# A change to a kernel

A Trainium2 kernel in Tile. Each change is traced through the code before it is run; then its result is given, and at the end why.

## The inputs

From the reference program:

~~~python
D_MODEL = 1024
BATCH = 1
SEQ = 512
DEPTH = 2
GRID_W = 64
CTX_LEN = 256
EPS = 1e-6
CONV_DIM = 512
CONV_K = 31
MLSTM_HEADS = 4
MLSTM_DIM = 1024
MLSTM_HEAD_DIM = MLSTM_DIM // MLSTM_HEADS
MLSTM_CHUNK = 64
M_INIT = -1e30
ATTN_HEADS = 8
ATTN_KV_HEADS = 2
ATTN_GROUP = ATTN_HEADS // ATTN_KV_HEADS
ATTN_HEAD_DIM = 64
ATTN_DIM = ATTN_HEADS * ATTN_HEAD_DIM
KV_DIM = ATTN_KV_HEADS * ATTN_HEAD_DIM
Q_BLOCK = 128
ROPE_THETA = 10000.0
D_FF = 2816
FFN_CONV_K = 3
N_BRANCH = 3
IN_SIZES = (2 * CONV_DIM, 3 * MLSTM_DIM, MLSTM_DIM, 4 * MLSTM_HEADS, ATTN_DIM, KV_DIM, KV_DIM, N_BRANCH * D_MODEL)
N_IN = sum(IN_SIZES)
kernel_name = "hybrid_conv_mlstm_gqa_prefix_dit_block"
_drawn_inputs = setup_inputs
def setup_inputs(seed: int = 0) -> dict:
    key = jax.random.key(seed)
    ks = jax.random.split(key, 32)
    f32 = jnp.float32
    D = D_MODEL
    L = DEPTH
    def nrm(i, shape, scale):
        return jax.random.normal(ks[i], shape, f32) * scale
    fb = jnp.linspace(3.0, 6.0, MLSTM_HEADS, dtype=f32)
    zh = jnp.zeros((MLSTM_HEADS,), f32)
    gate_base = jnp.concatenate([zh, fb, zh, fb])
    return {
        "x": nrm(0, (BATCH, SEQ, D), 1.0),
        "c": nrm(1, (BATCH, D), 1.0),
        "ctx": nrm(2, (BATCH, CTX_LEN, D), 1.0),
        "c_ctx": nrm(3, (D,), 1.0),
        "ada_w": nrm(4, (L, D, 6 * D), 0.5 * D ** -0.5),
        "ada_b": nrm(5, (L, 6 * D), 0.02),
        "norm1_w": 1.0 + nrm(6, (L, D), 0.02),
        "norm2_w": 1.0 + nrm(7, (L, D), 0.02),
        "w_in": nrm(8, (L, D, N_IN), D ** -0.5),
        "branch_gate_b": nrm(9, (L, N_BRANCH * D), 0.02),
        "conv_dw_w": nrm(10, (L, CONV_K, CONV_DIM), CONV_K ** -0.5),
        "conv_dw_b": nrm(11, (L, CONV_DIM), 0.02),
        "conv_ln_w": 1.0 + nrm(12, (L, CONV_DIM), 0.02),
        "conv_ln_b": nrm(13, (L, CONV_DIM), 0.02),
        "w_conv_out": nrm(14, (L, CONV_DIM, D), CONV_DIM ** -0.5),
        "mlstm_gate_b": gate_base + nrm(15, (L, 4 * MLSTM_HEADS), 0.1),
        "mlstm_norm_w": 1.0 + nrm(16, (L, MLSTM_DIM), 0.02),
        "w_mlstm_out": nrm(17, (L, MLSTM_DIM, D), MLSTM_DIM ** -0.5),
        "q_norm_w": 1.0 + nrm(18, (L, ATTN_HEAD_DIM), 0.02),
        "k_norm_w": 1.0 + nrm(19, (L, ATTN_HEAD_DIM), 0.02),
        "w_attn_out": nrm(20, (L, ATTN_DIM, D), ATTN_DIM ** -0.5),
        "w_out": nrm(21, (L, D, D), D ** -0.5),
        "ffn_w_up": nrm(22, (L, D, 2 * D_FF), D ** -0.5),
        "ffn_conv_w": nrm(23, (L, FFN_CONV_K, 2 * D_FF), FFN_CONV_K ** -0.5),
        "ffn_conv_b": nrm(24, (L, 2 * D_FF), 0.02),
        "ffn_w_down": nrm(25, (L, D_FF, D), D_FF ** -0.5),
    }
def setup_inputs(seed=0):
    import zlib
    import numpy as np
    out = dict(_drawn_inputs(seed))
    spreads = {}
    factors = {'norm1_w': 7.08,
     'norm2_w': 6.32,
     'branch_gate_b': 8.0,
     'conv_dw_b': 8.0,
     'conv_ln_w': 8.0,
     'conv_ln_b': 8.0,
     'mlstm_norm_w': 8.0,
     'q_norm_w': 8.0,
     'k_norm_w': 8.0,
     'ffn_conv_b': 6.809}
    for name, (base, spread) in spreads.items():
        noise = np.random.default_rng([zlib.crc32(name.encode()), seed]).standard_normal(out[name].shape)
        drawn = base * np.exp(spread * noise) if base else spread * noise
        out[name] = jnp.asarray(drawn.astype(out[name].dtype))
    for name, factor in factors.items():
        out[name] = (out[name] * factor).astype(out[name].dtype)
    return out
~~~

## The kernel

This version passes the check below. Parts that the changes do not touch are left out, as marked.

~~~python
from collections import deque
from contextlib import ExitStack
import numpy as np
import concourse.bass as bass
import concourse.tile as tile
from concourse import mybir
F32 = mybir.dt.float32
F32R = mybir.dt.float32r
AF = mybir.ActivationFunctionType
ALU = mybir.AluOpType
AX = mybir.AxisListType
PSUM = bass.MemoryType.PSUM
DRAM = bass.MemoryType.DRAM
D = 1024
KC = D // 128
L = 512
C = 256
T = L + C
# ... lines 19 to 32 left out
NEG = -1e30
O_CONV, O_Q, O_K, O_V, O_O = 0, 1024, 2048, 3072, 4096
O_G, O_AQ, O_AK, O_AV, O_BG = 5120, 5136, 5648, 5776, 5904
UNIT = 4
BLOCKS = (1400, 1368)
# ... lines 38 to 51 stand in the diff
ENGINES = {mybir.EngineType.PE, mybir.EngineType.DVE, mybir.EngineType.Activation, mybir.EngineType.Pool,
           mybir.EngineType.SP}
def span(a, n=128):
    return tuple(range(a, a + n))
def ffn_order(opt):
    out, waiting, i = [], None, 0
    groups = opt["fgroups"]
    for g, n in enumerate(groups):
        for j in range(n):
            if g < len(groups) - 1 and j == min(opt["skew"], n - 1) and waiting:
                out.append(waiting)
                waiting = None
            out.append(("up", i + j, 1))
        if waiting:
            out.append(waiting)
        waiting = ("down", i, n)
        i += n
    return out + [waiting]
PARS = dict(n1=(0, 8), adab=(8, 48), n2=(56, 8), cb=(64, 4), gb=(68, 1), qw=(69, 1), kw=(70, 1), fw0=(71, 66), fb0=(137, 22),
            bg=(159, 24), cw=(183, 124), lnw=(307, 4), lnb=(311, 4), mnw=(315, 8), fw1=(323, 66), fb1=(389, 22))
NPAR, NPRE, NHALF = 411, 56, 159
def layout(inp):
# ... lines 74 to 76 left out
    arr["xt"] = np.ascontiguousarray(np.concatenate([x, ctx], 0).T.reshape(KC, 128, T))
    cc = np.zeros((128, KC, 2), np.float32)
    cc[:, :, 0] = f["c"][0].reshape(KC, 128).T
    cc[:, :, 1] = f["c_ctx"].reshape(KC, 128).T
# ... lines 81 to 87 left out
    for l in range(DEPTH):
        cols = lambda v: v.reshape(-1, 128).T
# ... lines 90 to 98 left out
        gb = np.zeros((128, 1), np.float32)
        for i, p in ((0, 0), (1, 64), (2, 32), (3, 96)):
            gb[p:p + 4, 0] = g[4 * i:4 * i + 4]
        put(l, "gb", gb)
# ... lines 103 to 128 left out
    cos, sin = np.cos(ang).T, np.sin(ang).T
# ... lines 130 to 152 left out
class Weights:
    def __init__(self, nc, dram, l, pool, more):
        self.next, self.shared, self.more = None, False, more
        self.nc, self.dram, self.l, self.pool = nc, dram, l, pool
        self.units = BLOCKS[l] // UNIT
        self.blocks, self.loaded, self.raws, self.parts = [], 0, {}, {}
    def load(self, upto):
        while self.loaded < min(upto, self.units):
            u = self.loaded
            self.raws[u] = self.more(u) if self.shared and u % 2 else \
                self.pool.tile([128, UNIT * 128], F32, tag="raw", bufs=RAW, name=f"raw{self.l}_{u}")
# ... lines 164 to 167 left out
    def split(self, upto):
        if self.next and upto > self.units:
            self.next.split(upto - self.units)
        for u in range(len(self.parts), min(upto, self.units)):
            self.load(u + 1)
            raw = self.raws.pop(u)
            hi = self.pool.tile([128, UNIT * 128], F32R, tag="wh", name=f"wh{self.l}_{u}")
            lo = self.pool.tile([128, UNIT * 128], F32R, tag="wl", name=f"wl{self.l}_{u}")
            self.nc.scalar.activation(out=hi, in_=raw, func=AF.Copy)
            eng = self.nc.vector if self.shared and u % 2 else self.nc.gpsimd
            eng.tensor_tensor(out=lo, in0=raw, in1=hi.bitcast(F32), op=ALU.subtract)
            self.parts[u] = hi, lo
    def take(self, *specs):
        u, j = divmod(len(self.blocks), UNIT)
        if j == 0:
            self.split(u + 1)
        if j <= 1 < j + len(specs):
            self.split(u + SPLITS + 1)
# ... lines 186 to 188 left out
        o = slice(j * 128, (j + len(specs)) * 128)
        return [part[:, o] for part in self.parts[u]]
class Filler:
    def __init__(self, each=None):
        self.queue, self.late, self.each = deque(), [], each
    def add(self, *works):
        self.queue.extend(works)
    def chain(self, work):
        n = next(work, None)
        if n is not None:
            self.late.append([n, work])
    def tick(self):
        due = []
        for w in self.late:
            w[0] -= 1
            if w[0] <= 0:
                due.append(w)
# ... lines 206 to 208 left out
    def step(self):
# ... lines 210 to 218 left out
    def run(self, n):
        for _ in range(n):
            self.step()
    def trim(self):
        while self.queue and self.queue[0].gi_frame is None:
            self.queue.popleft()
        return bool(self.queue)
    def drain(self, left=0):
        while self.trim() and len(self.queue) > left:
            self.step()
# ... lines 229 to 231 left out
def build(tc, A):
# ... lines 233 to 235 left out
    with ExitStack() as es:
        es.enter_context(tc.manual_schedule(engines=ENGINES))
        cp = es.enter_context(tc.tile_pool(name="cst", bufs=1))
        xp = es.enter_context(tc.tile_pool(name="xp", bufs=8))
        wp = es.enter_context(tc.tile_pool(name="wp", bufs=3))
        tp = es.enter_context(tc.tile_pool(name="tp", bufs=1))
        dp = es.enter_context(tc.tile_pool(name="dp", bufs=1, space=DRAM))
        pp = es.enter_context(tc.tile_pool(name="pp", bufs=2, space=PSUM))
        uid = [0]
        def nm(s):
            uid[0] += 1
            return f"{s}_{uid[0]}"
        def alloc(tag, bufs, w, dt=F32):
            return tp.tile([128, w], dt, tag=tag, name=nm(tag), bufs=bufs)
        def big():
            return xp.tile([128, T], F32, tag="big", name=nm("big"))
        def t3(w=T):
            return alloc("t3", 3, w)
        def sg2():
            return alloc("sig", 2, T)
        def tb(dt=F32, w=T):
            return alloc("B", 8, w, dt)
        def tcc(dt=F32, w=T):
            return alloc("C", CB, w, dt)
        def tac(w, dt=F32):
            return alloc("AC", 4, w, dt)
        def tgl(w, dt=F32):
# ... lines 263 to 268 stand in the diff
            return pp.tile([128, w], F32, tag="pv", name=nm("pv"))
        def copy(out, in_):
            act.activation(out=out, in_=in_, func=AF.Copy)
        def gated(out, v, t):
            dve.scalar_tensor_tensor(out=out, in0=t, scalar=1.0, in1=v, op0=ALU.add, op1=ALU.mult)
        def lo_part(out, src, hi, eng=None):
            (eng or dve).tensor_tensor(out=out, in0=src, in1=hi.bitcast(F32), op=ALU.subtract)
# ... lines 276 to 284 left out
        for l in range(DEPTH):
            p_ = cp.tile([128, NPRE], F32, name=f"pre{l}")
            sp.dma_start(out=p_, in_=A["par"][l, :, 0:NPRE])
            pre.append(p_)
# ... lines 289 to 300 left out
        def layer_pars(l):
            p_ = tp.tile([128, NPAR - NPRE], F32, tag="par", name=nm("par"), bufs=1)
            sp.dma_start(out=p_, in_=A["par"][l, :, NPRE:NPAR])
            pars.append(p_)
            a_ = p_[:, NHALF - NPRE:]
# ... lines 306 to 316 left out
        def ada(l, vec):
# ... lines 318 to 320 left out
            for i, (k, j) in enumerate(order):
                r = ahead.popleft()
                if i + 2 < len(order):
                    ahead.append(ada_load(l, vec, *order[i + 2]))
# ... lines 325 to 330 left out
        def ada_end(l, vec, acc):
            rows = ada_room(l)[:, 0:256]
            copy(rows, acc[:, 0:256])
            yield
            tr = sm()
# ... lines 336 to 342 left out
        def ada_first():
            room = [tb] * 8 + [tcc] * 8 + [lambda w: tac(w)] * 4 + [lambda w: alloc("P", PB, w)] * 4 + \
                   [lambda w: tgl(w)] * 2 + [lambda w: alloc("sig", 2, w)] * 2 + [lambda w: alloc("rb", 2, w)] * 2 + [tb] * 2
# ... lines 346 to 354 left out
            def product(f, vec, rs):
                acc, tr, row = pv(), sm(), alloc("den", 1, 512)
                for k in range(KC):
                    c_ = 32 * (k % 4)
# ... lines 359 to 418 left out
        def spread(src, w, row=0):
# ... lines 420 to 424 left out
        def send_rows(out, src, w, row=0):
# ... lines 426 to 451 left out
        def half_spread(src, a, n):
            w, r = n // 2, sm()
            for c_ in range(2):
                for v_ in range(2):
                    g = 2 * v_ + c_
                    pe.matmul(r[64 * v_:64 * v_ + 64, c_ * w:c_ * w + w],
                              ident[:, 32 * g:32 * g + 1].to_broadcast([128, 64]), src[:, a:a + w], start=True, stop=True,
                              tile_position=(0, 64 * v_))
            return r[:, 0:n]
        class Norm:
            def __init__(self, l, nw, sc0, sh0, opt):
                self.opt = opt
                self.l, self.sc0, self.sh0, self.nw = l, sc0, sh0, nw
                self.acc = alloc("rs", 2, T)
                self.last = {}
                self.amul = None
                self.hs = []
            def square(self, k, x, seg):
                o, n, s = seg
                if k == 0:
                    act.activation(out=self.acc[:, o:o + n], in_=x[:, o:o + n], func=AF.Square)
                    return
                q = t3()
                act.activation(out=q[:, o:o + n], in_=x[:, o:o + n], func=AF.Square)
# ... lines 476 to 484 left out
            def factors(self, k0=0, n=KC):
                if self.amul is None:
                    self.amul = tp.tile([128, KC, 2], F32, tag="amul", name=nm("amul"), bufs=2)
                for q in range(2):
                    dve.scalar_tensor_tensor(out=self.amul[:, k0:k0 + n, q], in0=mods[self.l][:, self.sc0 + k0:self.sc0 + k0 + n, q],
                                             scalar=1.0, in1=par(self.l, self.nw, k0, n), op0=ALU.add, op1=ALU.mult)
            def parts(self):
                if self.amul is None:
                    self.factors()
                if not self.hs:
                    for k in range(KC):
                        self.hs.append((xp.tile([128, T], F32R, tag="hh", name=nm("hh")),
                                        xp.tile([128, T], F32R, tag="hl", name=nm("hl"))))
            def raw_block(self, xs, seg, k, r=None):
                o, n, s = seg
                y = t3()[:, o:o + n]
                if r is not None:
                    dve.tensor_tensor(out=y, in0=xs[k][:, o:o + n], in1=r[:, 0:n], op=ALU.mult)
                act.activation(out=y, in_=xs[k][:, o:o + n] if r is None else y, func=AF.Identity,
                               scale=self.amul[:, k, s:s + 1], bias=mods[self.l][:, self.sh0 + k, s:s + 1])
                return y
            def block_parts(self, y, seg, k):
# ... lines 507 to 509 left out
                lo_part(hl[:, o:o + n], y, hh[:, o:o + n], dve if k in self.opt["dve_lo"] else pool)
            def apply_scaled(self, xs, seg, ks):
# ... lines 512 to 514 left out
                for k, k1 in zip(ks, ks[1:] + [None]):
                    y, y0 = None if k1 is None else self.raw_block(xs, seg, k1), y
# ... lines 517 to 529 left out
                    self.block_parts(y0, seg, k)
        def accumulate(ps, w, h, k, n_k, sts, segs=None):
            for o, n, s in sts:
                so = o if segs is None else segs[s]
                for i, (w_, h_) in enumerate(((0, 0), (0, 1), (1, 0))):
# ... lines 535 to 541 stand in the diff
                    done(ps)
                yield
        def w_in(cols):
            return [("w_in", k * 128, cols) for k in range(KC)]
        def split(src, w, make, eng=None):
            hi, lo = make(), make()
            copy(hi[:, 0:w], src)
            lo_part(lo[:, 0:w], src, hi[:, 0:w], eng)
            return hi, lo
        xscr = dp.tile([KC, 128, T], F32, name="xscr")
        xs = []
        for k in range(KC):
            t = big()
            sp.dma_start(out=t, in_=A["xt"][k])
            xs.append(t)
        norm = Norm(0, "n1", 8, 0, OPT[0])
        more = lambda u: alloc("P", PB, UNIT * 128)
        W = Weights(nc, A["ws"], 0, wp, more)
        first = ada_first()
        next(first)
# ... lines 562 to 565 left out
        for f in range(2):
            next(first)
            norm.factors(4 * f, 4)
            for seg in (X, XC):
                norm.apply_scaled(xs, seg, range(4 * f, 4 * f + 4))
        fill = Filler()
        for l in range(DEPTH):
            opt = OPT[l]
            on = lambda name: dict(a=act, d=dve, p=pool)[opt[name]]
            wc = l < DEPTH - 1
            tq = T if wc else L
            both, own = [X, XC], [X, XC] if wc else [X]
            layer_pars(l)
            if l:
                W = W.next
            if wc:
                W.next = Weights(nc, A["ws"], l + 1, wp, more)
            plans.append(W.blocks)
            hs = norm.hs
# ... lines 585 to 596 left out
            gb = par(l, "gb")
# ... lines 598 to 603 left out
            NB = T // 128
            bias = tp.tile([128, 8, 21], F32, tag="bias", name=nm("bias"))
            emt = tp.tile([128, T // 256, 128], F32, tag="emt", name=nm("emt"))
            rdram = dp.tile([36, T], F32, name=f"rows{l}")
# ... lines 608 to 611 left out
            R = slice(0, 36)
            def mgates(gp):
                def rows(back):
                    out = []
                    for (no, n), so in (((0, L), C), ((L, C), 0)):
                        nat = slice(no, no + n)
                        if back:
                            nat = slice(no + n - 1, no - 1 if no else None, -1)
                        out.append((nat, slice(so, so + n)))
                    return out
                dirs = [(slice(0, 32), nat, sc) for nat, sc in rows(False)]
                dirs += [(slice(32, 36), nat, sc) for nat, sc in rows(True)]
                li, z, e, u, ln, lf, ms, g = [tcc() for _ in range(8)]
                act.activation(out=z[R, :], in_=gp[64:100, 0:T], func=AF.Identity, bias=gb[64:100])
                for P_, nat, sc in dirs:
                    act.activation(out=li[P_, sc], in_=gp[P_, nat], func=AF.Identity, bias=gb[P_])
                act.activation(out=e[R, :], in_=z[R, :], func=AF.Abs)
                act.activation(out=e[R, :], in_=e[R, :], func=AF.Exp, scale=-1.0)
                rm = sg2()
                pool.memset(rm[R, :], 1.0)
                pool.memset(rm[R, :].rearrange("p (b n) -> p b n", n=128)[:, :, 0:1], 0.0)
                pool.memset(emt, 1.0)
                yield 5
                dve.tensor_scalar(out=u[R, :], in0=e[R, :], scalar1=1.0, scalar2=None, op0=ALU.add)
                dve.scalar_tensor_tensor(out=e[R, :], in0=u[R, :], scalar=1.0, in1=e[R, :], op0=ALU.subtract,
                                         op1=ALU.subtract)
                yield 1
                act.activation(out=ln[R, :], in_=u[R, :], func=AF.Ln)
                dve.reciprocal(u[R, :], u[R, :])
                dve.tensor_tensor(out=e[R, :], in0=e[R, :], in1=u[R, :], op=ALU.mult)
                yield 2
                dve.tensor_tensor(out=ln[R, :], in0=ln[R, :], in1=e[R, :], op=ALU.subtract)
# ... lines 644 to 648 left out
                dve.tensor_tensor_scan(out=ms[R, :], data0=lf[R, :], data1=li[R, :], initial=NEG, op0=ALU.add, op1=ALU.max)
                yield 2
                dve.tensor_tensor_scan(out=g[R, :], data0=rm[R, :], data1=lf[R, :], initial=0.0, op0=ALU.mult, op1=ALU.add)
# ... lines 652 to 655 left out
                act.dma_start(out=rdram, in_=rr[R, :])
# ... lines 657 to 659 left out
                tot = g[R, :].rearrange("p (b n) -> p b n", n=128)[:, :, 127]
                css = t3()[:, 0:15]
                for d in range(1, NB):
                    o, n = offs[d], NB - d
                    if d == 1:
                        dve.tensor_copy(css[R, 0:n], tot[:, 0:n])
                    else:
                        dve.tensor_tensor(out=css[R, o:o + n], in0=css[R, offs[d - 1]:offs[d - 1] + n],
                                          in1=tot[:, d - 1:d - 1 + n], op=ALU.add)
                csx = t3()[:, 0:120].rearrange("p (a b) -> p a b", a=8)
                dve.tensor_tensor(out=csx[R], in0=css[R].rearrange("p (o n) -> p o n", o=1).to_broadcast([36, 8, 15]),
                                  in1=selrow[R].rearrange("p (n o) -> p n o", o=1).to_broadcast([36, 8, 15]), op=ALU.mult)
# ... lines 672 to 681 left out
                bps = sm()
                cps = bps[:, 256:376]
                pe.matmul(cps, one[R, :].to_broadcast([36, 128]), csx[R].rearrange("p a b -> p (a b)"), start=True, stop=True)
                for b in range(NB):
                    pe.matmul(bps[:, b * 36:b * 36 + 36], be[R, b * 128:b * 128 + 128], ident[R, 0:36], start=True, stop=True)
                bv = bps[:, 0:NB * 36].rearrange("p (b i) -> p i b", i=36)
                dve.tensor_copy(bias[:, 0:4, 0:2], bv[:, 0:4, 4:6])
                dve.tensor_copy(bias[:, 0:4, 2:6], bv[:, 0:4, 0:4])
                dve.tensor_copy(bias[:, 4:8, 0:2], bv[:, 32:36, 5:3:-1])
                dve.tensor_copy(bias[:, 4:8, 2:6], bv[:, 32:36, 3::-1])
                cv = cps.rearrange("p (i n) -> p i n", n=15)
                for d in range(1, NB):
                    n = NB - d
                    dve.tensor_tensor(out=bias[:, :, 6 + offs[d]:6 + offs[d] + n], in0=cv[:, :, offs[d]:offs[d] + n],
                                      in1=bias[:, :, 0:n], op=ALU.add)
# ... lines 697 to 700 left out
            def bcol(dr, h, key, query):
                j, b = scan_block(key, dr), scan_block(query, dr)
                c_ = j if j == b else 6 + offs[b - j] + j
                return bias[:, dr * 4 + h, c_:c_ + 1]
            qk_of, v_of = {}, {}
            def qk_part(h, i):
                w, sts = (tq, own) if i < 2 else (T, both)
                def done(ps):
                    qk_of.setdefault(h, []).append(split(ps[:, 0:w], w, lambda: tb(F32R)))
                return proj(w_in(span((O_Q, O_K)[i // 2] + h * HD + i % 2 * 128)), hs, sts, done)
            def v_proj(h):
                va, vb = mm(), sm()
                vps = [va[:, b * 256:b * 256 + 256] for b in range(4)] + [vb[:, b * 256:b * 256 + 256] for b in range(2)]
                for kk in range(KC):
                    wh, wl = W.take(*[("w_in", kk * 128, span(O_V + h * HD + j * 128)) for j in range(2)])
                    hh, hl = hs[kk]
                    for b in range(NB):
                        bs = slice(b * 128, b * 128 + 128)
                        for i, (h_, w_) in enumerate(((hh, wh), (hh, wl), (hl, wh))):
                            pe.matmul(vps[b], h_[:, bs], w_, start=(kk == 0 and i == 0 and b % 2 == 0),
                                      stop=(kk == KC - 1 and i == 2), skip_group_check=True)
                    if kk < KC - 1:
                        yield
                vh, vl = [], []
                for i in range(2):
                    vh.append(tcc(F32R))
                    vl.append(tcc(F32R))
                for ps, po, i, o, n in ((va, 0, 0, 0, 768), (va, 768, 1, 0, 256), (vb, 0, 1, 256, 512)):
                    copy(vh[i][:, o:o + n], ps[:, po:po + n])
                    lo_part(vl[i][:, o:o + n], ps[:, po:po + n], vh[i][:, o:o + n])
                v_of[h] = vh, vl
                yield
            gw = GP if wc else HALF + L + HALF
            cw = CW if wc else L
            cacc = []
            def conv(i):
                half = []
                yield from proj(w_in(span(O_CONV + i * 128)), hs, own, half.append)
                yield from proj(w_in(span(O_CONV + CONV + i * 128)), hs, own, lambda pg: conv_in(i, half[0], pg))
            def conv_in(i, pa, pg):
                sg = sg2()
                act.activation(out=sg[:, 0:tq], in_=pg[:, 0:tq], func=AF.Tanh, scale=0.5)
# ... lines 743 to 745 left out
                if wc:
# ... lines 747 to 760 left out
                taps.extend([lambda j=j: tap(j) for j in range(TAPS)])
                cacc.append(a)
            sigs = {}
            def o_gate(h, j):
                def done(ps):
                    t = alloc("rs", 2, T)
                    act.activation(out=t[:, 0:tq], in_=ps[:, 0:tq], func=AF.Tanh, scale=0.5)
# ... lines 768 to 770 left out
            gates = iter(opt["gates"])
            def bgate():
                g = next(gates)
                def done(ps):
                    t = sg2()
                    act.activation(out=t[:, 0:tq], in_=ps[:, 0:tq], func=AF.Tanh, scale=0.5,
                                   bias=par(l, "bg", g[0] * 8 + g[1]))
                    sgs[g] = t
                return proj(w_in(span(O_BG + g[0] * D + g[1] * 128)), hs, own, done)
            rope = []
            def qk_norm(ps, sts, nw, t):
                w = sum(n for _, n, _ in sts)
                sq = t3()
                act.activation(out=sq[:, 0:w], in_=ps[:, 0:w], func=AF.Square)
                act.activation(out=t[:, 0:w], in_=ps[:, 0:w], func=AF.Identity, scale=nw)
                yield 3
                for o, n, s in sts:
                    half_sums(sq, o, n)
                yield 4
                for o, n, s in sts:
                    r = half_spread(sq, o, n)
                    dve.tensor_tensor(out=t[:, o:o + n], in0=t[:, o:o + n], in1=r, op=ALU.mult)
                while len(rope) < 2:
                    rope.append(alloc("rb", 2, 512))
# ... lines 795 to 803 left out
            def chunk(c_):
                def done(ps):
                    ocs[c_] = tgl(T) if c_ < 2 else tb() if c_ == 2 else alloc("rs", 2, T)
                    fill.chain(qk_norm(ps, own, par(l, "qw"), ocs[c_]))
                return proj(w_in(span(O_AQ + c_ * 64, 64) + span(O_AQ + (c_ + 4) * 64, 64)), hs, own, done)
            groups = ([(4, 1)] if wc else []) + [(0, 0), (2, 0)]
            def decay(h, grp, pieces):
                b0, s = grp
                qs = slice(b0 * 128, b0 * 128 + 256)
# ... lines 813 to 816 left out
                yield opt["rows_gap"]
                if s == 0:
                    full = [2, 3] if b0 == 0 else [0, 1]
                    for c_ in range(2):
                        t = tcc()
                        pieces.append((4 + c_, t, 0, 0, 512, 0))
                        pieces.append((full[c_], t, 512, 256 if b0 == 0 else 0, 256, 512))
                t = tcc()
                pieces.append((b0, t, 0, 0, 384, 0))
                pieces.append((b0 + 1, t, 384, 128, 384, 512))
                for masked in (False, True):
                    if masked:
# ... lines 829 to 832 left out
                        yield opt["mask_gap"]
                    for key, t, off, a0, w, _ in pieces:
                        for x in range(w // 128):
                            c0 = a0 + x * 128
                            dr, qb = c0 // 256, b0 + (c0 % 256) // 128
                            if (qb == key) == masked:
                                act.activation(out=t[:, off + x * 128:off + x * 128 + 128], in_=rb[:, c0:c0 + 128],
                                               func=AF.Exp, bias=bcol(dr, h, key, qb))
            def scores(grp, q, k, pieces, pair):
                b0, s = grp
                qs = slice(b0 * 128, b0 * 128 + 256)
                ps = sm()
                for n_, (key, t, off, a0, w, _) in enumerate(pieces[2 * pair:2 * pair + 2]):
                    sc = ps[:, n_ * 256:n_ * 256 + 256]
                    ksl = slice(key * 128, key * 128 + 128)
# ... lines 848 to 852 left out
                for n_, (key, t, off, a0, w, _) in enumerate(pieces[2 * pair:2 * pair + 2]):
# ... lines 854 to 906 left out
            def apply_v(ps, parts, ki, v):
                vh, vl = v
                key, _, p_ = parts[ki]
# ... lines 910 to 917 left out
            def head_squares(ht, o, n):
                sq = [t3(), t3()]
# ... lines 920 to 928 left out
            def head_norm(h, ht):
                sq = head_squares(ht, 0, tq)
# ... lines 931 to 939 left out
            def group_norm(h, ht, o, n):
                sq = head_squares(ht, o, n)
# ... lines 942 to 952 left out
            def splits(i, o, n):
                if i not in ogs:
                    ogs[i] = tb(F32R), tcc(F32R)
                hi, lo = ogs[i]
# ... lines 957 to 959 left out
            def head_step(h, what, i):
                at = h, i
# ... lines 962 to 991 left out
                elif what == "s":
                    for j in range(2 * NH - 2):
                        splits(j, 0, tq)
                        yield 1
            def head(h):
                adds, steps = opt["heads"][h]
                for what in adds.split():
                    if what == "c":
                        fill.add(conv(h))
                    elif what[0] == "o":
                        fill.add(o_gate(h, int(what[1])))
                    elif what[0] == "x":
                        fill.add(chunk(int(what[1])))
                    elif what == "b":
                        fill.add(bgate())
                    elif what == "q":
                        fill.add(*[qk_part(h + 1, i) for i in range(4)])
                    elif what == "v":
                        fill.add(v_proj(h + 1))
                pos = 0
                for step in steps.split():
                    at, what = step.split(":")
                    fill.run(int(at) - pos)
                    pos = int(at)
                    if what == "D*":
                        for i in range(opt["early"]):
                            fill.chain(head_step(h + 1, "D", i))
                    else:
                        fill.chain(head_step(h, what[0], int(what[1:] or 0)))
            for what in opt["first"].split():
                if what == "g":
                    fill.add(proj(w_in(tuple(gate)), hs, both, lambda ps: fill.chain(mgates(ps))))
                elif what in "qQK":
                    fill.add(*[qk_part(0, i) for i in dict(q=range(4), Q=(0, 1), K=(2, 3))[what]])
                elif what == "v":
# ... lines 1027 to 1032 left out
            for i in range(opt["early"]):
# ... lines 1034 to 1039 left out
            def mlstm_out(m):
                def done(ps):
                    mg[m] = big()
                    gated(mg[m][:, 0:tq], ps[:, 0:tq], sgs[1, m][:, 0:tq])
                return proj([("w_mlstm_out", k * 128, span(m * 128)) for k in range(KC)], (ogs[k] for k in range(KC)), own, done)
            csegs = [(o, 0 if s == 0 else L + HALF, n) for o, n, s in own]
            def conv_norm():
                while taps:
                    yield 1
                s01, q01 = alloc("rs", 2, T), alloc("rs", 2, T)
# ... lines 1050 to 1054 left out
                for o, a, n in csegs:
# ... lines 1056 to 1059 left out
                    for i in range(4):
                        t = q01 if i == 0 else t3()
                        act.activation(out=t[:, o:o + n], in_=cacc[i][:, a:a + n], func=AF.Square)
# ... lines 1063 to 1066 left out
                    w = n // 4
                    ps = row_sums([q01], o, w)
                    rsqrt(q01[:, o:o + w], ps[:, 0:w], 1.0 / CONV)
                yield 4
                for o, a, n in csegs:
# ... lines 1072 to 1088 stand in the diff
            def key_parts():
                yield from qk_norm(mx_.pop("kp"), both, par(l, "kw"), kn)
                yield 2
                for v_ in range(2):
                    own_, oth = slice(64 * v_, 64 * v_ + 64), slice(64 - 64 * v_, 128 - 64 * v_)
                    a = tb(F32R)
                    copy(a[own_, :], kn[own_, :])
                    b = tb(F32R)
                    dve.tensor_copy(b[own_, :], kn[own_, :])
                    lo_part(a[oth, :], kn[own_, :], a[own_, :])
# ... lines 1099 to 1101 left out
                    ks_.append(a)
                    kr.append(b)
                    yield 3
            def keys():
                def done(ps):
                    mx_["kp"] = ps
                    fill.chain(key_parts())
                return proj(w_in(span(O_AK)), hs, both, done)
            def values():
                def done(ps):
                    copy(av[:, 0:T], ps[:, 0:T])
                    vt.extend([tb(F32R).rearrange("p (b n) -> p b n", n=192) for _ in range(3)])
                    for i, (lo_, hi_, val) in enumerate(((0, 4, 1.0), (0, 2, 1.0), (2, 4, 0.0), (0, 4, 0.0))):
                        t = vt[(0, 1, 1, 2)[i]]
                        pool.memset(t[:, lo_:hi_, 64:128].bitcast(F32), val)
                    fill.chain(transposed())
                return proj(w_in(span(O_AV)), hs, both, done)
            def vblock(b, low):
                i = 6 * low + b
                return vt[i // 4][:, i % 4, :]
            def transposed():
                for i in range(3):
                    yield 3
                    tps = sm()
                    for b in range(2):
                        c0 = (2 * i + b) * 128
                        pe.matmul(tps[:, b * 128:b * 128 + 128], av[:, c0:c0 + 128], ident, start=True, stop=True)
                    src = tps[:, 0:256].rearrange("p (b v x) -> p b v x", b=2, v=2)
                    bh, bl = [vt[j // 4][:, j % 4:j % 4 + 2, :].rearrange("p b (g x) -> p b g x", x=64)[:, :, 0:3:2, :]
                              for j in (2 * i, 6 + 2 * i)]
                    copy(bh, src)
                    lo_part(bl, src, bh)
            def branch_out(m, matrix, src, branch):
                def done(ps):
                    t = t3()
                    gated(t[:, 0:tq], ps[:, 0:tq], sgs[branch, m][:, 0:tq])
                    on("add").tensor_tensor(out=mg[m][:, 0:tq], in0=mg[m][:, 0:tq], in1=t[:, 0:tq], op=ALU.add)
                specs = [(matrix, c if branch == 2 else c * 128, span(m * 128)) for c in range(4)]
                return proj(specs, src, own, done)
            heads, ready = {}, set()
            def prepare(i):
                v_, qn = i % 2, ocs[i // 2]
                own_, oth = slice(64 * v_, 64 * v_ + 64), slice(64 - 64 * v_, 128 - 64 * v_)
                o0 = 64 - 64 * v_
                q1, q2 = tcc(F32R), tcc(F32R)
                copy(q1[own_, 0:tq], qn[own_, 0:tq])
                copy(q1[oth, 0:tq], qn[own_, 0:tq])
                pool.memset(q2[oth, 0:tq].bitcast(F32), 0.0)
                lo_part(q2[own_, 0:tq], qn[own_, 0:tq], q1[own_, 0:tq])
                heads[i] = q1, q2
                mx = tp.tile([128, 8], F32, tag="mx", name=nm("mx"), bufs=2)
                mc = tp.tile([128, 8], F32, tag="mc", name=nm("mc"), bufs=2)
                yield 3
                for o, n, s in own:
                    q0, nb = o // 128, n // 128
                    if s == 0:
                        for qb in range(q0, q0 + nb):
# ... lines 1159 to 1161 left out
                            yield opt["prep"]
                    m_ = mc if s == 0 else mx
                    for qb in range(q0, q0 + nb, 2):
                        ps = pv()
                        for j in range(2):
                            pe.matmul(ps[:, j * C:j * C + C], q1[:, (qb + j) * 128:(qb + j) * 128 + 128], ks_[v_][:, L:T],
                                      start=(j == 0), stop=True, skip_group_check=True)
                        dve.reduce_max(out=m_[:, qb:qb + 2], in_=ps.rearrange("p (j n) -> p j n", j=2), axis=AX.X)
                        if qb + 2 < q0 + nb:
                            yield opt["prep"]
# ... lines 1172 to 1181 left out
                    if s == 0 and wc:
# ... lines 1183 to 1185 left out
            def conv_parts():
                for i in range(4):
                    sg, zz = tcc(), tcc()
                    for o, a, n in csegs:
                        src = cacc[i][:, a:a + n]
                        act.activation(out=sg[:, o:o + n], in_=src, func=AF.Tanh, scale=par(l, "lnw", i), bias=par(l, "lnb", i))
                        dve.tensor_scalar(out=zz[:, o:o + n], in0=src, scalar1=par(l, "lnw", i), scalar2=par(l, "lnb", i),
                                          op0=ALU.mult, op1=ALU.add)
                    yield 2
                    gated(zz[:, 0:tq], zz[:, 0:tq], sg[:, 0:tq])
                    yield 1
                    ys.append((tac(T, F32R), tcc(F32R)))
# ... lines 1198 to 1201 left out
            kn, av = t3(), t3()
# ... lines 1203 to 1217 left out
            def attend(j):
                i, qo, n_q, b, ki, _ = items[j]
# ... lines 1220 to 1228 left out
                p_ = t3()
# ... lines 1230 to 1267 left out
            for c_ in range(4):
                hi, lo = tac(T, F32R), tcc(F32R)
                copy(hi[:, 0:tq], ocs[c_][:, 0:tq])
                lo_part(lo[:, 0:tq], ocs[c_][:, 0:tq], hi[:, 0:tq])
                ao.append((hi, lo))
            fill.drain()
            ms_ = []
            for m in range(KC):
                fill.add(branch_out(m, "w_attn_out", ao, 2))
                if m + 2 < KC:
                    fill.add(bgate())
                fill.drain()
                hi, lo = tb(F32R), tcc(F32R)
                copy(hi[:, 0:tq], mg[m][:, 0:tq])
                lo_part(lo[:, 0:tq], mg[m][:, 0:tq], hi[:, 0:tq])
                ms_.append((hi, lo))
            xs = []
            for m in range(KC):
                t = big()
                sp.dma_start(out=t[:, 0:tq], in_=(A["xt"] if l == 0 else xscr)[m][:, 0:tq])
                xs.append(t)
            segs = [X, XC] if wc else [XA, XB]
            norm = Norm(l, "n2", 32, 24, opt)
            def residual(ps, m, seg, gain, po=None):
                o, n, s = seg
                po = o if po is None else po
                dve.scalar_tensor_tensor(out=xs[m][:, o:o + n], in0=ps[:, po:po + n], scalar=gain[:, m, s:s + 1],
                                         in1=xs[m][:, o:o + n], op0=ALU.mult, op1=ALU.add)
            halved = tp.tile([128, KC, 2], F32, tag="amul", name=nm("halved"), bufs=2)
            dve.tensor_scalar(out=halved, in0=mods[l][:, 16:24, :], scalar1=0.5, scalar2=None, op0=ALU.mult)
            def merged(m, seg):
                o, n, s = seg
                po = o if wc else 0
                def done(ps):
                    residual(ps, m, seg, halved, po)
                    norm.square(m, xs[m], seg)
                return proj([("w_out", k * 128, span(m * 128)) for k in range(KC)], ms_, [(po, n, s)], done,
                            None if wc else (o, 0))
            fill.each = None
            fill.add(*[merged(m, segs[0]) for m in range(KC)])
            W.shared = not wc
# ... lines 1309 to 1326 left out
            def conv3(i, half, ps):
                fw, fb = (lambda j: par(l, f"fw{half}", 3 * i + j)), par(l, f"fb{half}", i)
                t = tac(T)
                act.activation(out=t[:, 0:tq], in_=ps[:, 0:tq], func=AF.Identity, scale=fw(1), bias=fb)
# ... lines 1331 to 1336 left out
            def up_end(i, ua, ps):
# ... lines 1338 to 1340 left out
                act.activation(out=sg[:, 0:tq], in_=ug[:, 0:tq], func=AF.Tanh)
                yield 1
                gated(sg[:, 0:tq], ug[:, 0:tq], sg[:, 0:tq])
                dve.tensor_tensor(out=sg[:, 0:tq], in0=sg[:, 0:tq], in1=ua[:, 0:tq], op=ALU.mult)
                yield 3
                us[i] = tb(F32R), tcc(F32R)
                copy(us[i][0][:, 0:tq], sg[:, 0:tq])
                yield 2
                lo_part(us[i][1][:, 0:tq], sg[:, 0:tq], us[i][0][:, 0:tq])
            def up(i):
                u = []
                yield from proj(up_cols(i, 0), hs, own, lambda ps: u.append(conv3(i, 0, ps)))
                yield from proj(up_cols(i, 1), hs, own, lambda ps: fill.chain(up_end(i, u[0], ps)))
            def up_first():
                pss = [mm(), mm()]
                for seg in segs:
                    for half in range(2):
                        for k in range(KC):
                            accumulate(pss[half], W.take(up_cols(0, half)[k]), hs[k], k, KC, [seg])
                            yield
                fill.chain(up_end(0, conv3(0, 0, pss[0]), pss[1]))
            def down(m, ug, sts, done):
                n_g = len(ug)
                return proj([("ffn_w_down", i * 128, span(m * 128)) for i in ug], (us[i] for i in ug), sts, done)
# ... lines 1365 to 1368 left out
            for kind, i0, n_g in ffn_order(opt):
# ... lines 1370 to 1389 left out
                else:
                    norm = Norm(l + 1, "n1", 8, 0, OPT[l + 1])
# ... lines 1392 to 1395 left out
                    for seg in segs:
                        W.shared = seg == segs[1]
                        fill.add(*[down(m, ug, [seg], lambda ps, m=m, seg=seg: out(ps, m, seg)) for m in range(KC)])
                        if seg == segs[1]:
                            fill.run(4)
                            fill.chain(norm.apply(xs, segs[0], 8, 3))
                        fill.drain()
            fill.settle() if l == DEPTH - 1 else None
            assert len(W.blocks) == BLOCKS[l], (l, len(W.blocks))
        return plans
def kernel(**inputs):
    import concourse.bacc as bacc
    from concourse.bass_utils import run_bass_kernel_spmd
    arrays = layout(inputs)
    nc = bacc.Bacc("TRN2", target_bir_lowering=False, num_devices=1)
    A = {k: nc.dram_tensor(k, v.shape, mybir.dt.from_np(v.dtype), kind="ExternalInput").ap() for k, v in arrays.items()}
# ... lines 1412 to 1418 left out
    return np.ascontiguousarray(got.reshape(D, L).T).reshape(1, L, D)
~~~

## The check

Each version is built for the chip and then run in the instruction-level simulator with its race detector on. The run must end, and the outputs must be finite and agree with the reference within bounds. A version can fail by a data race, a semaphore race, a deadlock, NaN or inf, wrong values, a read of memory that it has not written, or a refusal by the build. The simulator fills memory that was never written with NaN and refuses most reads of bytes that still belong to an earlier tile. Tile gives a tile its slot at its first write; tiles of one tag take their slots in the order in which the code first writes them, while other ready work may be reordered; a deadlock over slots is found when the kernel is built.

## Change 1, to the kernel above

~~~diff
--- before.py
+++ after.py
@@ -38,14 +38,13 @@
 HEADS = [["c o0 o1 q v", "0:D1 2:S0 6:R0 9:S1 18:D2 22:V0 24:R1 26:S2 41:R2 44:V1 60:V2 60:D*"]] * 3 +     [["c o0 o1 b b x0", "0:D1 2:S0 6:R0 9:S1 18:D2 24:R1 26:S2 28:V0 40:R2 44:V1 52:s 56:V2"]]
 HEADS1 = [["c o0 o1 q v", "2:S0 13:D1 17:R0 23:S1 39:R1 40:V0 60:D* 62:V1"]] * 3 +     [["c o0 o1 b b x0", "2:S0 13:D1 17:R0 23:S1 39:R1 40:V0 53:s 56:V1"]]
 COMMON = dict(
-    outs="b 2 b 3 b 4 b 5 b 6 b 7",
     gates=[(branch, m) for branch in (1, 0, 2) for m in range(KC)],
     score_gap=5, rows_gap=4, mask_gap=2, prep=2)
-OPT = [dict(COMMON, heads=HEADS, early=1, norm_gap=10, first="g q v",
+OPT = [dict(COMMON, partial=2, heads=HEADS, early=1, norm_gap=10, first="g q v",
             fgroups=[4, 4, 4, 4, 2, 4], skew=2,
             exp2=(0, 1, 2, 3, 4, 5), lo_pool=(0, 1, 2, 5),
             ylo="p", add="d", dve_lo=(0, 2, 4, 6)),
-       dict(COMMON, heads=HEADS1, early=1, norm_gap=14, first="Q g K v",
+       dict(COMMON, partial=4, heads=HEADS1, early=1, norm_gap=14, first="Q g K v",
             fgroups=[4, 3, 4, 4, 3, 4], skew=1,
             exp2=(0, 1, 2), lo_pool=(2, 5),
             ylo="d", add="p", dve_lo=(0, 1, 3, 5, 6, 7))]
@@ -263,6 +262,12 @@
             return alloc("G", 2, w, dt)
         def mm():
             return pp.tile([128, 1024], F32, tag="mm", name=nm("mm"))
+        halves = []
+        def mm_half():
+            if not halves:
+                t = mm()
+                halves.extend([t[:, 512:1024], t[:, 0:512]])
+            return halves.pop()
         def sm(w=512):
             return pp.tile([128, w], F32, tag="sm", name=nm("sm"))
         def pv(w=512):
@@ -535,7 +540,7 @@
                     pe.matmul(ps[:, o:o + n], w[w_], h[h_][:, so:so + n], start=(k == 0 and i == 0 and o % 512 == 0),
                               stop=(k == n_k - 1 and i == 2), skip_group_check=True)
         def proj(specs, hs, sts, done, segs=None):
-            ps = mm()
+            ps = mm() if max(o + n for o, n, _ in sts) > 512 else mm_half()
             for k, (spec, h) in enumerate(zip(specs, hs, strict=True)):
                 accumulate(ps, W.take(spec), h, k, len(specs), sts, segs)
                 if k == len(specs) - 1:
@@ -1072,17 +1077,17 @@
                     r_ = spread(q01[:, o:o + n // 4], n // 4)
                     for i in range(4):
                         dve.tensor_tensor(out=cacc[i][:, a:a + n], in0=cacc[i][:, a:a + n], in1=r_[:, 0:n], op=ALU.mult)
-            og_ = [mlstm_out(0), mlstm_out(1)]
+            og_ = [mlstm_out(m) for m in range(opt["partial"])]
             for g_ in og_:
                 for _ in range(6):
                     next(g_)
                     fill.tick()
             fill.settle()
-            fill.add(*og_)
+            fill.add(*og_[:2])
             fill.run(4)
             fill.chain(conv_norm())
-            for what in opt["outs"].split():
-                fill.add(bgate() if what == "b" else mlstm_out(int(what)))
+            for m in range(2, KC):
+                fill.add(bgate(), og_[m] if m < len(og_) else mlstm_out(m))
             fill.drain()
             background_all()
             ks_, kr, vt = [], [], []
~~~

### Trace

1. The diff, hunk by hunk.
   - Options: `outs` goes; `partial` is 2 in layer 0 and 4 in layer 1.
   - `mm_half()`: a persistent list `halves` hands out columns 0:512, then 512:1024, of one `mm` tile (PSUM tag `mm`, `bufs=2`, 4 KiB per partition).
   - `proj`: an extent of 512 columns or less takes a half, otherwise a whole `mm()`.
   - Outs: `og_` holds `partial` generators, each advanced six times. Two are queued at once, and the rest follow in the `bgate`/`mlstm_out` loop.

2. PSUM space and banks. `mm` takes 2 x 4 KiB, `sm` 2 x 2 KiB and `pv` 2 x 2 KiB, which is 16 KiB or all eight banks, as before. Each half is 512 fp32, exactly one 2 KiB bank. Does one projection's `start=True` damage the other half? The Trainium skill's PSUM page says that a `first_mm` matmul clears bits only in the bank holding its output. The halves are different banks, so sharing a tile does no harm to the sums. Matmul into PSUM and the ScalarE or VectorE read are the same operand kinds as before.

3. Which projections take halves? `X` covers the 512 columns of x. In layer 0, `own = [X, XC]` reaches column 768, so `own` and `both` projections use `mm()`. Those that can take halves are `merged(m, segs[0])`, eight of them, and the final `down` with `[seg]` for `X`, eight more. Both visible counts are even, so both visible batches pair up. The intermediate `down` lines are left out.

4. In layer 1, `wc` is false and `own = [X]`, so extent 512 takes a half. `both` still takes a whole tile. `done` closures index `ps[:, 0:w]` with `w = tq = 512`, which fits a 512-wide slice. `merged` there uses `po = 0` with `segs` remapping the source, so `XA` and `XB` start at column 0 of their half. The bounds hold.

5. Lifetime. A tile has one slot until all its accessors are finished; the two halves do not release separately. A leftover half therefore keeps its slot until someone takes it and finishes with it. Question: is `halves` empty when the four `og_` generators start in layer 1?

6. Count for layer 1, entered with `halves` empty.
   - `first="Q g K v"`: `Q` is `qk_part(0, 0)` and `(0, 1)` over `own`, two halves, one tile. `g`, `K` and `v` are whole tiles. Leftover 0.
   - Heads 0 to 2, `c o0 o1 q v`: `conv` runs two `own` projections, `o0` and `o1` one each, and `q` has two over `own`. That is 6 halves per head. Leftover 0 after each.
   - Head 3, `c o0 o1 b b x0`: 2 + 2 + 2 + 1 = 7 halves. `chunk(0)` runs `proj(..., own, done)` and takes columns 0:512 of a fresh tile, Ta. Leftover 1: `Ta[:, 512:1024]`.

7. Is `x0` issued before `og_`? In the queue arithmetic, 16 + 8 + 8 + 8 + 8 + 8 = 56 steps, and the last step of head 3 is `56:V1`. The draining between heads is left out. Independently, the old code opened two whole `mm` tiles in `mlstm_out(0)` and `mlstm_out(1)` and then queued them behind whatever remained. An unstarted `x0` ahead of them would have wanted a third tile with both slots open. So it was issued by then.

8. The `og_` loop with leftover 1. `ps` is assigned at the first `next`, so halves go out in this order:
   - `og_[0]`: `Ta[:, 512:1024]`, six of eight k steps. Its seventh and eighth steps and its `done` come later.
   - `og_[1]`: fresh tile Tb, columns 0:512, six steps.
   - `og_[2]`: `Tb[:, 512:1024]`, six steps.
   - `og_[3]`: `halves` is empty, so `mm()` makes Tc and its first matmul goes to Tc columns 0:512.
   
   Ta and Tb hold both `mm` slots at that point.

9. Can Ta be released before Tc is written? Its remaining accessors are `og_[0]` steps seven and eight and `gated(mg[0]..., ps...)`. They are traced only after `fill.add(*og_[:2])`, inside `fill.run(4)`. Tb likewise waits for the rest of `og_[1]` and `og_[2]`. `tc.manual_schedule(engines=ENGINES)` names PE among the engines whose order is taken from the code, so the Tc matmul stands ahead of those remaining matmuls on PE. Tc waits for a slot, and each slot waits for PE instructions behind Tc. That is a cycle. `fill.tick()` and `fill.settle()` advance only chained work; no visible line there finishes `og_[0]`.

10. Would a different parity escape? With `halves` empty the four outputs would fill exactly Ta and Tb. `og_[0]` and `og_[1]` then finish first and free one tile for `bgate`, so the scheme is consistent only for even parity. An odd count from layer 0's left-out `down` lines, or an extra chunk in the left-out lines after the heads, would change that. The printed counts come in pairs or eights apart from `x0`.

11. The other changed places. In layer 0, `partial=2` gives two whole tiles. The loop `for m in range(2, KC)` yields `b 2 b 3 ... b 7`, the same as the removed `outs`. In layer 1, `og_[2]` and `og_[3]` are already begun, and adding them to the queue continues them. Each call to `mlstm_out(m)` makes its own `ogs` iterator, and six `next` calls reach only `ogs[0]` to `ogs[5]`, which the `s` step (`range(2 * NH - 2)`) has made. Their `sgs[1, m]` gates are queued before them.

12. Weighing. Values, banks and bounds hold up. The fault is the odd `x0` half before four open partial sums in layer 1: three tiles are needed from two slots with PE order fixed. It does not depend on timing, and the build is forecast to report the slot deadlock. The remaining doubt lies in the left-out lines that could alter parity.

Verdict before the run: it deadlocks (chance of passing: 17 in 100).

### Result

The version deadlocked.

~~~text
DeadlockException: Deadlock detected!
Tile wh1_95_20140 (needed by I-20142, InstActivation from kernel.py::175) is waiting for a slot of tag 'wh' of pool 'wp' (bufs=3); all of that tag's slots are held by wh1_92_20085, wh1_93_20103, wh1_94_20121.
Tile mm_1892_20128 (needed by I-20129, InstMatmult from kernel.py::540) is waiting for a slot of tag 'mm' of pool 'pp' (bufs=2); all of that tag's slots are held by mm_1855_19846, mm_1886_20056.
Tile raw1_98_20150 (needed by I-20151, InstDMACopy from kernel.py::163) is waiting for a slot of tag 'raw' of pool 'wp' (bufs=3); all of that tag's slots are held by raw1_95_20095, raw1_96_20113, raw1_97_20132.
If the tiles on a line above must be live at the same time, raise bufs= for their tag or give some of them another tag.
  line 1419, in kernel: with tile.TileContext(nc, schedule_with_timeline_sim=True) as tc:
~~~

## Trying a fix

Steps 6 to 9 found it: mm_1892_20128, wanted by I-20129, is Tc; mm_1855_19846 is Ta, mm_1886_20056 Tb. The `wh` and `raw` lines follow from the stuck PE. The repair tried here starts `og_` on fresh pairs; `mm()` likewise is kept from leaving a spare half pinning a slot.

~~~diff
--- before.py
+++ after.py
@@ -262,4 +262,5 @@
             return alloc("G", 2, w, dt)
         def mm():
+            halves.clear()
             return pp.tile([128, 1024], F32, tag="mm", name=nm("mm"))
         halves = []
@@ -1078,4 +1079,5 @@
                     for i in range(4):
                         dve.tensor_tensor(out=cacc[i][:, a:a + n], in0=cacc[i][:, a:a + n], in1=r_[:, 0:n], op=ALU.mult)
+            halves.clear()
             og_ = [mlstm_out(m) for m in range(opt["partial"])]
             for g_ in og_:
~~~

Ta ends with `x0`, so the four outputs fill exactly two tiles; `og_[0]` and `og_[1]` finish before the next `bgate` needs a slot. Dropping the spare half shifts later parity, which could pin a slot under `up_first`, whose `pss` wants two tiles; the clear in `mm()` prevents that, since a pair then holds only consecutive requests. PSUM space is unchanged. The remaining risk is a second fault in SBUF slots or left-out lines, which the deadlock hid. Chance of passing: 83 in 100.

The patched version passed the check.

The pass confirms that starting `og_` on fresh pairs removes the slot cycle, so the patch cures the fault. No second fault showed under this check; the patched version was not run on a chip. `partial=4` stays; a spare half's bank is given up. The patch was not run without the clear in `mm()`, so neither its need nor the parity risk at `up_first` is proven.

## Why change 1 failed

The rule comes from the code and the message: a new `mm` tile must not be wanted while every slot's release waits on matmuls that stand later in PE's code order, which `manual_schedule(engines=ENGINES)` fixes. Before the change, the same six-step loop opened only two whole tiles, one for each of the two slots.

On a chip. The build stops while the instructions are being ordered, so no program exists and nothing reaches a chip.

The trace in hindsight. Step 8 decided it, on the parity of step 6: 2 + 18 + 7 = 27 halves, one left over. Step 9 gave the cycle that the message confirms. Step 5 says too much: a spare half keeps its slot only if a later request takes it. One that is dropped has no accessor and holds nothing, so in the patched version Ta ends with the last reader of `x0`. Step 7 rested partly on left-out draining lines, but its argument from the old two-tile opening is sound. Step 10 left the parity open to unseen lines; the deadlock and the pass of the patched version, which drops the spare half before `og_`, agree with an odd count. The later queueing and gate order in step 11 ran in the patched version, where they held.

To carry over. When one PSUM tile is handed out in halves to several open accumulations, count the halves taken before them, parity included, and check that no new tile is wanted while every slot waits on work that stands later in the same ordered queue.
